# A change to a kernel

A Trainium2 kernel in raw Bass. Each change is traced through the code before it is run; then its result is given, and at the end why.

## The inputs

From the reference program:

~~~python
D_MODEL = 1024
BATCH = 1
SEQ = 512
DEPTH = 1
EPS = 1e-6
NEG_INF = -1e30
FORCE_SCORE = 1e4
N_BRANCH = 3
GMLP_WIDTH = 1024
GMLP_GROUPS = 4
GMLP_GROUP_DIM = GMLP_WIDTH // GMLP_GROUPS
GMLP_CHUNK = 128
NSA_HEADS = 16
NSA_KV_GROUPS = 4
NSA_HEAD_DIM = 64
NSA_HPG = NSA_HEADS // NSA_KV_GROUPS
NSA_Q_WIDTH = NSA_HEADS * NSA_HEAD_DIM
NSA_KV_WIDTH = NSA_KV_GROUPS * NSA_HEAD_DIM
CMP_BLOCK = 32
CMP_STRIDE = 16
CMP_HIDDEN = 256
SEL_BLOCK = 64
SEL_TOP_N = 16
WINDOW = 512
NSA_Q_CHUNK = 64
RNN_WIDTH = 1024
RNN_HEADS = 16
RNN_HEAD_DIM = RNN_WIDTH // RNN_HEADS
CONV_WIDTH = 4
LRU_C = 8.0
D_FF = -(-8 * D_MODEL // (3 * 256)) * 256
IN_SPLITS = (GMLP_WIDTH, GMLP_WIDTH, NSA_Q_WIDTH, 6 * NSA_KV_WIDTH, N_BRANCH * NSA_HEADS, RNN_WIDTH, RNN_WIDTH, N_BRANCH * D_MODEL)
D_IN = sum(IN_SPLITS)
DEPTH_2 = 2
ATT_PATTERNS = ((128, 1), (512, 4), (2048, 16))
N_ATT_GROUPS = 3
ATT_HEADS_PER_GROUP = 4
ATT_HEAD_DIM = 128
ATT_OUT = ATT_HEADS_PER_GROUP * ATT_HEAD_DIM
def setup_inputs(seed=0):
    out = dict(first_inputs(seed))
    for name, value in second_inputs(seed + 1).items():
        if name != "x":
            out[name + "_2"] = value
    return out
def setup_inputs(seed=0):
    import zlib
    import numpy as np
    out = dict(_drawn_inputs(seed))
    spreads = {}
    factors = {'gmlp_ln_g': 2.895,
     'gmlp_ln_b': 3.111,
     'nsa_pe_k': 8.0,
     'rnn_ba': 6.623,
     'rnn_bx': 4.555,
     'norm_w_2': 8.0,
     'b_ada_2': 8.0,
     'ret_gn_w_2': 8.0,
     'final_norm_w_2': 5.71}
    for name, (base, spread) in spreads.items():
        noise = np.random.default_rng([zlib.crc32(name.encode()), seed]).standard_normal(out[name].shape)
        drawn = base * np.exp(spread * noise) if base else spread * noise
        out[name] = __import__('jax').numpy.asarray(drawn.astype(out[name].dtype))
    for name, factor in factors.items():
        out[name] = (out[name] * factor).astype(out[name].dtype)
    return out
~~~

## The kernel

This version passes the check below. Parts that the changes do not touch are left out, as marked.

~~~python
from contextlib import ExitStack
from typing import NamedTuple
import numpy as np
import concourse.bass as bass
from concourse import mybir
ALU = mybir.AluOpType
ACT = mybir.ActivationFunctionType
F32 = mybir.dt.float32
F32R = mybir.dt.float32r
BF16 = mybir.dt.bfloat16
I32 = mybir.dt.int32
AX = mybir.AxisListType.X
P = 128
SEQ = 512
TB = SEQ // P
DM = 1024
KT = DM // P
# ... lines 18 to 29 left out
AH = 4
# ... lines 31 to 36 left out
B_ID, B_CAUSAL, B_D1, B_D2, B_CMP = 0, 128, 256, 1152, 1408
# ... lines 38 to 48 left out
VEC_ROWS = (("rnn_conv_w", V_CONV, 32), ("rnn_conv_b", V_CONVB, 8), ("rnn_ba", V_BA, 8),
# ... lines 50 to 52 left out
class Sets(NamedTuple):
# ... lines 54 to 58 left out
    bank: int
HEAD_SETS = (Sets(0, 1, 1, 0, 1, 7), Sets(0, 1, 0, 1, 0, 3), Sets(1, 0, 0, 1, 0, 3), Sets(1, 0, 1, 1, 1, 4))
# ... lines 61 to 64 left out
    qb, b, n = ((0, 0, 2), (1, 0, 2), (2, 0, 1), (2, 1, 1), (3, 0, 1), (3, 1, 1))[v]
# ... lines 66 to 188 left out
class Chain:
    def __init__(self, eng, sem, turn=0, per=0):
        self.eng, self.sem, self.base, self.per, self.n = eng, sem, turn * per, per, 0
    def put(self, ins):
        ins.then_inc(self.sem, 1)
        self.n += 1
    def sync(self):
        self.eng.wait_ge(self.sem, self.base + self.n)
# ... lines 197 to 199 left out
    def end(self):
        assert not self.per or self.per == self.n, f"{self.sem}: {self.n} steps, not {self.per}"
def build(nc, a):
    ctx = ExitStack()
    with ctx:
        def sb(name, shape, dt=F32):
            return ctx.enter_context(nc.sbuf_tensor(name, shape, dt))
        def sem(name):
            return ctx.enter_context(nc.semaphore(name))
        raw = sb("raw", [P, 2, 4, W])
        w_split = sb("w_split", [P, 2, 2, 4, W], F32R)
        h_act = sb("h_act", [P, 2, KT, SEQ], F32R)
        y_act = sb("y_act", [P, 2, KT, SEQ], F32R)
        y_end = nc.sbuf_base
        def y_home(name, part, kt, tiles, dt):
            return nc.alloc_sbuf_tensor_at(name, [P, tiles, SEQ], dt,
                                           offset=y_end - 4 * SEQ * ((2 - part) * KT - kt))
        y_early = [y_home(f"y_early{part}", part, 0, 3, F32)[:, :, :].rearrange("p a b -> p (a b)")
                   for part in range(2)]
        ks0_hi, ks0_lo = y_home("ks0_hi", 0, 3, 4, F32R), y_home("ks0_lo", 1, 3, 4, F32R)
        ks1_late = [y_home(f"ks1_lo{2 * part}", part, 7, 1, F32R) for part in range(2)]
        stage = sb("stage", [P, 4, SEQ])
        stage_end = nc.sbuf_base
        ks1_hi = nc.alloc_sbuf_tensor_at("ks1_hi", [P, 4, SEQ], F32R, offset=stage_end - 16 * SEQ)
        xres = sb("xres", [P, TB, DM])
        qs1 = nc.alloc_sbuf_tensor_at("qs1", [P, HPG, 2, SEQ], F32R, offset=nc.sbuf_base - 32 * SEQ)
        R0 = sb("R0", [P, 4096])
        R2 = sb("R2", [P, 4096])
        qs0 = nc.alloc_sbuf_tensor_at("qs0", [P, HPG, 2, SEQ], F32R, offset=nc.sbuf_base - 32 * SEQ)
        merged = sb("merged", [P, KT, SEQ])
        merged_end = nc.sbuf_base
        kc = nc.alloc_sbuf_tensor_at("kc", [P, 9, P], F32R, offset=merged_end - 4 * (4096 - 1024))
        cmask = nc.alloc_sbuf_tensor_at("cmask", [P, TB, HPG, 32], BF16, offset=merged_end - 2 * TB * P)
        R5 = sb("R5", [P, 2304])
        R5_end = nc.sbuf_base
        def residue_home(name, tiles, end):
            return nc.alloc_sbuf_tensor_at(name, [P, tiles, SEQ], F32R, offset=end - 4 * tiles * SEQ)
        residue_homes = [(residue_home("res_hi0", 4, y_end - 4 * KT * SEQ), residue_home("res_hi1", 4, stage_end)),
                         (residue_home("res_lo0", 4, y_end), residue_home("res_lo1", 3, R5_end),
                          residue_home("res_lo2", 1, merged_end))]
        residue_tiles = [[t[:, k, :] for t in homes for k in range(t.shape[1])] for homes in residue_homes]
        gate_bc = sb("gate_bc", [P, DM])
        ks1_odd = nc.alloc_sbuf_tensor_at("ks1_lo_odd", [P, 2, SEQ], F32R, offset=nc.sbuf_base - 4 * DM)
        cs_tab = sb("cs_tab", [P, 2, SEQ])
        vecs = sb("vecs", [P, V_END])
# ... lines 245 to 250 stand in the diff
        ident = cf[:, C_ID:C_ID + P]
        ident_b = cb[:, B_ID:B_ID + P]
        mT = merged
        X1 = xres[:, :, :].rearrange("p a b -> p (a b)")
        qs = [qs0, qs1]
# ... lines 256 to 261 stand in the diff
                     for t in (X1[:, 2048:4096], y_early[0][:, 0:1024], y_early[1][:, 0:1024])]
        w1 = [[w1k[:, lp, :] for lp in range(16)],
              [t[:, lp, :] for t in w1v_parts for lp in range(t.shape[1])]]
        kc2 = M1.rearrange("p (a g t) -> p a g t", a=2, g=4)
        flat = [t[:, 0:64 * NCMP].rearrange("p (l g n) -> p l g n", l=16, g=4) for t in (X1, R5)]
        h1_flat = y_early[0][:, 1024:1520]
        h1 = h1_flat.rearrange("p (a h n) -> p a h n", a=2, h=2)
        w2 = y_early[1][:, 1024:1280].rearrange("p (a h n) -> p a h n", a=2, h=2)
        kc_parts = kc[:, 0:8, P - 32:P].rearrange("p (b a) n -> p a b n", a=2)
        kc_hi, kc_lo = kc_parts[:, 0, :, :], kc_parts[:, 1, :, :]
        kc_columns = kc[:, :, :].rearrange("p a n -> p (a n)")
        def key_window(part, b, hp):
            first = P * (2 * b + part) + P - 32 - 32 * hp
            return kc_columns[:, first:first + P]
        Vt = [t.rearrange("p (t n) -> p t n", t=TB) for t in (R5[:, 0:1024], M1[:, 2560:3584])]
        vc = M1[:, 3584:3840].rearrange("p (g n) -> p g n", g=4)
        Pn = M1[:, 0:1536].rearrange("p (s k) -> p s k", s=3)
        PTn = M1[:, 1536:2560].rearrange("p (s k) -> p s k", s=2)
        R0_quarters = R0[:, :].rearrange("p (a n) -> p a n", a=4)
        Pc = R0_quarters[:, :, 0:512].rearrange("p b (a n) -> p b a n", n=32)
        PcT = [R0_quarters[:, 0, 512:1024], R0_quarters[:, 1, 512:1024], R5[:, 1024:1536], R5[:, 1536:2048]]
        gS = R5[:, 2048:2240].rearrange("p (a t n) -> p a t n", a=2, t=TB)
        vt = R0[:, :].rearrange("p (t n) -> p t n", t=TB)
        ln_bc = R2[:, 2048:4096].rearrange("p (a n) -> p a n", a=2)
        ws = gate_bc[:, 0:512].rearrange("p (g s) -> p g s", g=4)
        wsT = gate_bc[:, 512:1024].rearrange("p (g s) -> p g s", g=4)
        bs_bc = gate_bc[:, 0:512].rearrange("p (g s) -> p g s", g=4)
        xrT = X1.rearrange("p (f t) -> p f t", f=KT)
        xcT = R2[:, :].rearrange("p (f t) -> p f t", f=KT)
        rT = R0[:, 0:2048].rearrange("p (f t) -> p f t", f=4)
        iT = R0[:, 2048:4096].rearrange("p (f t) -> p f t", f=4)
        bd = R5[:, 0:2048].rearrange("p (a f n) -> p a f n", a=2, f=KT)
        row0 = R0[:, :].rearrange("p (t n) -> p t n", t=TB)
        gains = R2[:, :].rearrange("p (a n) -> p a n", a=4)
        modulated = M1[:, 0:2048].rearrange("p (k t) -> p k t", k=KT)
        qa = R0[:, 0:1536].rearrange("p (g t) -> p g t", g=NG)
# ... lines 298 to 323 left out
        ada = sb("ada", [P, LAYERS + 1, ADA_COLS])
        norm_w = sb("norm_w", [P, LAYERS + 1, KT])
        mod_cols = sb("mod_cols", [P, 1, ADA_COLS])
# ... lines 327 to 329 left out
        cm = sb("cm", [P, 3, 64])
# ... lines 331 to 336 left out
        raw_in = [sem("raw_in0"), sem("raw_in1")]
        set_free = [sem("set0_free"), sem("set1_free")]
        ada_in = [sem(f"ada_in{n}") for n in range(ADA_PARTS)]
        x_in = [sem(f"x_in{tb}") for tb in range(TB)]
        (w_hi, w_lo, first_half_done, bank_done, staged, stage_used, hi_made, act_lo, params_in,
         w1_in, vecs_ps, vecs_ready, x_ready, xn_ready, ss_ready, gain_in, merged_ready) = [
            sem(n) for n in """w_hi w_lo first_half_done bank_done staged stage_used hi_made act_lo
            params_in w1_in vecs_ps vecs_ready x_ready xn_ready ss_ready gain_in
            merged_ready""".split()]
        (pos_in, ang_ready, cs_ready, lam_exp, lam_ready, cond_ready) = [
            sem(n) for n in "pos_in ang_ready cs_ready lam_exp lam_ready cond_ready".split()]
        (q_hi, q_lo, kc2_ready, k_hi, k_lo, v_ready, zero_ready, flat_ready, h1_ps, h1_ready, kcvc_ps, kc_rounded,
         kcvc_ready, cmp_ps, cmp_sub, cmp_exp, pc_ready, pct_ps, pct_act, pct_dve, s_ready, mx_ready, exp_done, fac_ready, p_ready,
         t_ready, pt_act, pt_dve, o_ps) = [
            sem(n) for n in """q_hi q_lo kc2_ready k_hi k_lo v_ready zero_ready flat_ready h1_ps h1_ready
            kcvc_ps kc_rounded kcvc_ready cmp_ps cmp_sub cmp_exp pc_ready pct_ps pct_act pct_dve s_ready mx_ready exp_done
            fac_ready p_ready t_ready pt_act pt_dve o_ps""".split()]
        (gm_in, bs_in, gm_masked, gv_raw, gv_ready, gv_normed, gvn_ready, gw_ps, gw_ready, mix_ps, y_ready) = [
            sem(n) for n in """gm_in bs_in gm_masked gv_raw gv_ready gv_normed gvn_ready gw_ps gw_ready mix_ps
            y_ready""".split()]
        (rx_ready, xc_ready, bd_zero, bd_in, rg_ps, rg_sig, rg_exp, rg_tanh, rg_sq, h_ready, mo_ready,
         fo_zero, fo_ready, mod_in, ada_used, ada_summed, ada_ps, ada_ready, mod_cols_ready, mod_ps, mod_ready) = [
            sem(n) for n in """rx_ready xc_ready bd_zero bd_in rg_ps rg_sig rg_exp rg_tanh rg_sq h_ready
            mo_ready fo_zero fo_ready mod_in ada_used ada_summed ada_ps ada_ready mod_cols_ready mod_ps mod_ready""".split()]
        residues_ready, ident_in = sem("residues_ready"), sem("ident_in")
        (qk_ready, av_ready, za_ready, a_s, a_mx, a_exp, a_fac, a_p, a_t, a_pta, a_ptd,
         a_o, a_spread, a_swap, a_apart, a_weight) = [sem(n) for n in """qk_ready av_ready za_ready a_s a_mx a_exp
            a_fac a_p a_t a_pta a_ptd a_o a_spread a_swap a_apart a_weight""".split()]
        (ret_in, rprod, rot_ready, vz_ready, rs_ps, am_ready, ro_ps, yr_dve, yr_mul, yr_ready, rtr_ps,
         out_done) = [sem(n) for n in """ret_in rprod rot_ready vz_ready rs_ps am_ready ro_ps
            yr_dve yr_mul yr_ready rtr_ps out_done""".split()]
        (own_start, own_conv, own_scan, own_merge,
         own_layer, own_ret, own_merge_l2, own_merge_c) = [
            sem(n) for n in """dve_start dve_conv dve_scan dve_merge dve_layer dve_ret dve_merge_ret dve_merge_c""".split()]
        var_ready, dev_ready, rstd_ready = sem("var_ready"), sem("dev_ready"), sem("rstd_ready")
        rows_done, full_ready, out_ready = sem("rows_done"), sem("full_ready"), sem("out_ready")
        post_ss, post_var, post_dev = sem("post_ss"), sem("post_var"), sem("post_dev")
        post_half, fo_half, x_half, half_squared = sem("post_half"), sem("fo_half"), sem("x_half"), sem("half_squared")
# ... lines 375 to 380 stand in the diff
            weights = a["weights"]
            for name, lo, rows in VEC_ROWS[:5]:
                sp.dma_start(stage[lo:lo + rows, 0, 0:P], a[name]).then_inc(vec_rows_in, 16)
            sp.wait_ge(x_in[0], 16)
            sp.dma_start(raw[:, 0, 0:2, :].rearrange("p t n -> p (t n)"), weights[0, 0, :, 0:2 * W]).then_inc(raw_pieces[0], 16)
            sp.dma_start(raw[:, 0, 2:4, :].rearrange("p t n -> p (t n)"), weights[0, 0, :, 2 * W:4 * W]
                         ).then_inc(raw_in[0], 16)
            for tb in (2, 3):
                sp.dma_start(xres[:, tb, :], a["x"][0, tb * P:(tb + 1) * P, :]).then_inc(x_in[tb], 16)
            sp.wait_ge(raw_in[0], 16)
            sp.dma_start(raw[:, 1, :, :].rearrange("p t n -> p (t n)"), weights[0, 1]).then_inc(raw_in[1], 16)
            def load_to(first, end):
                with sp.Fori(first, end) as g:
                    for half in range(2):
                        sp.wait_ge(w_lo, 2 * g + half - 1)
                        sp.dma_start(raw[:, half, :, :].rearrange("p t n -> p (t n)"),
                                     weights[bass.ds(g, 1), half, :, :].rearrange("a p n -> (a p) n")
                                     ).then_inc(raw_in[half], 16)
            def load_values(g, panel, heads, lo, width):
                for half in range(2):
                    sp.wait_ge(w_lo, 2 * g + half - 1)
                    for h in range(heads):
                        sp.dma_start(raw[:, half, :, h * width:(h + 1) * width],
                                     weights[panel + h, half, :, :].rearrange("p (k n) -> p k n", k=4)[:, :, lo:lo + width]
                                     ).then_inc(raw_in[half] if h == heads - 1 else raw_pieces[half], 16)
            first = 1
            for l in range(LAYERS):
                for name, h, heads, lo, width in (("v0", 0, AH, 0, P), ("pair0", 0, 2, P, 2 * P), ("pair1", 2, 2, P, 2 * P)):
                    g = at("layer." + name, l).g
                    load_to(first, g)
                    load_values(g, at("layer.head.v", l, h).g, heads, lo, width)
                    first = g + 1
            load_to(first, GROUPS_RUN)
            for tb in range(TB - 1):
                sp.wait_ge(out_ready, tb + 1)
                sp.dma_start(a["out"][0, tb * P:(tb + 1) * P, :], row0[:, tb, :]).then_inc(out_done, 16)
            for n in range(2):
                sp.wait_ge(out_ready, TB + n)
                sp.dma_start(a["out"][0, (TB - 1) * P:, n * W:(n + 1) * W], row0[:, TB - 1, n * W:(n + 1) * W]
                             ).then_inc(out_done, 16)
            sp.wait_ge(out_done, 16 * (TB + 1))
        @block.gpsimd
        def _(pool):
            def load_gain(norm, name):
                pool.dma_start(gains[:, GAIN_SLOT[norm], :], a[name].partition_broadcast(P)).then_inc(gain_in, 16)
            pool.dma_start(cf[:, :], a["const_f"]).then_inc(ident_in, 16)
            for name, lo, rows in VEC_ROWS[5:]:
                pool.dma_start(stage[lo:lo + rows, 0, 0:P],
                               a[name] if name[0] != "g" else a[name].rearrange("(f p) -> f p", p=P)
                               ).then_inc(params_in, 16)
            pool.dma_start(cb[:, :], a["const_b"]).then_inc(params_in, 16)
            pool.dma_start(ada[:, :, :], a["ada_b_columns"]).then_inc(mod_in, 16)
            pool.dma_start(norm_w[:, :, :], a["norm_w_columns"]).then_inc(mod_in, 16)
            pool.dma_start(stage[:, 1, :].bitcast(I32), a["positions_2"].partition_broadcast(P)
                           ).then_inc(pos_in, 16)
            for n, name in enumerate(("nsa_wk2", "nsa_wv2")):
                pool.dma_start(w2[:, n, :, :], a[name].rearrange("(h p) n -> p h n", p=P)
                               ).then_inc(w1_in, 16)
            wv1 = a["nsa_wv1"].rearrange("(l p) n -> p l n", p=P)
            pool.wait_ge(xn_ready, TB)
            pool.dma_start(w1v_parts[1], wv1[:, 8:12, :]).then_inc(w1_in, 16)
            pool.dma_start(w1v_parts[2], wv1[:, 12:16, :]).then_inc(w1_in, 16)
            pool.dma_start(w1v_parts[0], wv1[:, 0:8, :]).then_inc(w1_in, 16)
# ... lines 444 to 449 stand in the diff
                for kvn, v0 in enumerate((V_PEK, V_PEV)):
                    for lp in range(CMP_L // 2):
                        span = kc2[:, kvn, two, 2 * lp:2 * lp + CMP_S * (NCMP - 1) + 1:CMP_S]
                        pe_l = vecs[:, v0 + lp:v0 + lp + 1].unsqueeze(2).to_broadcast([P, 2, NCMP])
                        pool.tensor_tensor(flat[kvn][:, lp, two, :], span, pe_l, ALU.add).then_inc(flat_ready, 1)
            pool.wait_ge(h1_ps, 1)
            pool.memset(Pc[:, :, :, NCMP:32], 0.0).then_inc(zero_ready, 1)
            pool.memset(cmask[:, :, :, :], 0.0).then_inc(zero_ready, 1)
            pool.memset(kc[:, :, :].bitcast(F32), 0.0).then_inc(zero_ready, 1)
            pool.wait_ge(zero_ready, 2)
            masks = cb[:, B_CMP:B_END].rearrange("p (q n) -> p q n", q=TB)
            ones = cf[:, C_ONE:C_ONE + 1].unsqueeze(2).to_broadcast([P, TB, NCMP])
            for hp in range(HPG):
                pool.tensor_tensor(cmask[:, :, hp, 0:NCMP], masks, ones, ALU.mult).then_inc(zero_ready, 1)
            for u in range(UNITS):
                gp, hp, g, qb, b, n = unit(u)
                nk = (qb + 1) * P
                pool.wait_ge(fac_ready, u + 1)
                probs = Pn[:, u % 3, 0:n * nk].rearrange("p (b k) -> p b k", b=n)
                pool.tensor_tensor(probs, probs, nsa_fac[:, u % 4, 0:n].unsqueeze(2).to_broadcast([P, n, nk]), ALU.mult
                                   ).then_inc(p_ready, 1)
            pool.wait_ge(o_ps, 4 * HPG)
            pool.dma_start(ws, a["gmlp_ws"].rearrange("g t s -> t g s")).then_inc(gm_in, 16)
            pool.dma_start(ln_bc[:, 0, :], a["gmlp_ln_g"].partition_broadcast(P)).then_inc(gm_in, 16)
            pool.dma_start(ln_bc[:, 1, :], a["gmlp_ln_b"].partition_broadcast(P)).then_inc(gm_in, 16)
            pool.wait_ge(gm_in, 48)
            pool.tensor_tensor(ws, ws, cf[:, C_TRIL:C_TRIL + P].unsqueeze(1).to_broadcast([P, 4, P]),
                               ALU.mult).then_inc(gm_masked, 1)
            pool.wait_ge(act_lo, at("merge_b.gate", 0).l)
            pool.memset(R5[:, 0:2048], 0.0).then_inc(bd_zero, 1)
            pool.wait_ge(bd_zero, 1)
            for n, name in enumerate(("rnn_wa", "rnn_wx")):
                for two in range(2):
                    lo = two * 64
                    pool.dma_start(bd[lo:lo + 64, n, :, lo:lo + 64],
                                   a[name].rearrange("(f two) i o -> two i f o", two=2)[two]
# ... lines 486 to 510 left out
            with pool.Fori(0, LAYERS) as l:
                pool.wait_ge(act_lo, at("layer.norm", l).l + 2 * KT)
                for kt in range(KT):
                    for part in range(2):
                        source = h_act[:, part, kt, :].bitcast(F32).rearrange("p (i r) -> p r i", r=RES)
                        ones = cf[:, C_ONE:C_ONE + 1].unsqueeze(2).to_broadcast([P, RES, P])
                        pool.tensor_tensor(residue_tiles[part][kt].rearrange("p (r i) -> p r i", r=RES),
                                           source, ones, ALU.mult).then_inc(residues_ready, 1)
                with pool.Fori(0, AH) as h:
                    pool.wait_ge(a_fac, AH * l + h + 1)
                    for probs, share in ((P0_block[0].unsqueeze(1), shares_of[:, 0, 0:1]),
                                         (P0[:, 0:768].rearrange("p (q k) -> p q k", q=TB - 1), shares_of[:, 0, 1:TB]),
                                         (P12, shares_of[:, 1, :])):
                        pool.tensor_tensor(probs, probs, share.unsqueeze(2).to_broadcast(list(probs.shape)), ALU.mult
# ... lines 525 to 550 left out
        def _(act):
# ... lines 552 to 690 left out
            def keys(gp, S):
# ... lines 692 to 701 left out
                for b in range(2):
                    act.wait_ge(bank_done, 4 * c.g + 3 + b)
                    for g in range(2):
                        src = PS[64 * g:64 * g + 64, 4 * S + 2 + b, :]
                        for lo in (0, 64):
                            act.activation(ks[gp][0][2 * b + g][lo:lo + 64, :], src, ACT.Copy).then_inc(k_hi, 1)
                split_hi(c.g + 1, 1)
            def queries(gp):
                c = at("nsa.q", gp)
                split_hi(c.g + 1, 0)
                for hp in range(HPG):
                    act.wait_ge(bank_done, 4 * c.g + hp + 1)
                    for g in range(2):
                        act.activation(qs[gp][64 * g:64 * g + 64, hp, g, :], PS[64 * g:64 * g + 64, hp, :],
# ... lines 716 to 726 left out
            keys(0, 0)
# ... lines 728 to 735 left out
            keys(1, 1)
# ... lines 737 to 745 left out
            for hp in range(HPG):
                last = act.activation(vc[32 * hp:32 * hp + NCMP, :, :],
# ... lines 748 to 757 left out
            def exps(u):
                gp, hp, g, qb, b, n = unit(u)
                nk = (qb + 1) * P
# ... lines 761 to 763 left out
                for k in range(n):
                    last = act.activation(Pn[:, u % 3, k * nk:(k + 1) * nk], PS[:, 4 + u % 2, k * nk:(k + 1) * nk],
# ... lines 766 to 768 left out
            def o_hi(k):
                act.wait_ge(o_ps, k + 1)
                rows = slice(64 * (k % 2), 64 * (k % 2) + 64)
                act.activation(y_act[rows, 0, k // 2, :], PS[rows, 7, :], ACT.Copy).then_inc(hi_made, 1)
# ... lines 773 to 783 left out
            for u in range(UNITS + 2):
                if u < UNITS:
                    gp, hp, g, qb, b, n = unit(u)
# ... lines 787 to 828 left out
            for n in range(2):
                act.wait_ge(mix_ps, 8)
                act.wait_ge(h_ready, 4 * n)
                for i, (to, v0) in enumerate(((rT, V_BA), (iT, V_BX))):
                    for f in range(4):
                        act.wait_ge(rg_ps, 8 * n + 4 * i + f + 1)
                        act.activation(to[:, f, :], PS[:, 4 * i + f, :], ACT.Sigmoid,
# ... lines 836 to 897 left out
            for l in range(LAYERS):
# ... lines 899 to 918 left out
                def queries_keys(name, h, S, to, scale, count, behind=lambda: None, values=None):
# ... lines 920 to 923 left out
                    for g in range(NG):
                        act.wait_ge(bank_done, 4 * c.g + g + 1)
                        src, dst = PS[:, 4 * S + g, :], to[:, g, :]
# ... lines 927 to 936 left out
                def keys(h, behind=lambda: None, values=None):
# ... lines 938 to 944 left out
                def exps(h):
                    it, bank = AH * l + h, 4 * HEAD_SETS[h].s
                    act.wait_ge(a_mx, 2 * it + 1)
                    for r in range(RES):
                        last = act.activation(P12[:, r, :], PS[:, bank + r // 2, r % 2 * 256:r % 2 * 256 + 256], ACT.Exp,
# ... lines 950 to 952 left out
                    for qb in range(TB):
                        lo, width = (qb - 1) % TB * 256, 256 if qb else P
                        last = act.activation(P0_block[qb], PS[:, bank + 2 + lo // W, lo % W:lo % W + width], ACT.Exp,
# ... lines 956 to 961 left out
                keys(0, values=AH)
# ... lines 963 to 965 left out
                keys(1, lambda: pt_evacs(0))
                exps(1)
                queries(2)
                keys(2, lambda: pt_evacs(1), AH + 1)
# ... lines 970 to 972 left out
                keys(3, lambda: pt_evacs(2))
# ... lines 974 to 989 left out
                def transposed(h):
                    it = RH * l + h
                    for b in range(2):
                        act.wait_ge(rtr_ps, 2 * it + b + 1)
                        act.activation(y_act[:, 0, bass.ds(2 * h + b, 1), :], PS[:, 6 + b:7 + b, :],
# ... lines 995 to 1046 left out
        def _(dve):
# ... lines 1048 to 1078 left out
            def modulated_split(own, l, part, kts):
                cols = slice(256 * part, 256 * part + 256)
                before = None
                for kt in list(kts) + [None]:
                    if kt is not None:
                        dve.wait_ge(full_ready, 2 * KT * l + KT * part + kt + 1)
                        own.put(dve.tensor_copy(h_act[:, 0, kt, cols], modulated[:, kt, :]))
                    if before is not None:
                        dve.wait_ge(own_layer, own.n - (kt is not None))
# ... lines 1088 to 1149 left out
            def merge_part(name, sem_own, first, tiles, n, *turns, early=lambda: None, middle=lambda: None,
# ... lines 1151 to 1162 left out
                for j in range(4):
                    dve.wait_ge(bank_done, 4 * c.g + j + 1)
                    dve.wait_ge(staged, c.s - 3 + j)
                    to = merged[:, bass.ds(4 * n + j, 1), :]
                    if first:
                        dve.tensor_tensor(to, PS[:, 4 + j:5 + j, :], stage[:, j:j + 1, :], ALU.mult
                                          ).then_inc(merged_ready, 1)
                    else:
                        own.link(dve.tensor_tensor(stage[:, j, :], PS[:, 4 + j, :], stage[:, j, :], ALU.mult))
                        dve.tensor_tensor(to, to, stage[:, j:j + 1, :], ALU.add).then_inc(merged_ready, 1)
# ... lines 1173 to 1234 left out
            dve.wait_ge(params_in, 16 * (len(VEC_ROWS) - 4))
# ... lines 1236 to 1252 left out
            def keys(gp, S):
                c = at("nsa.k", gp)
                split_lo(c.g + 1, 0)
                for b in range(2):
                    for g in range(2):
                        rows = slice(64 * g, 64 * g + 64)
                        dve.wait_ge(k_hi, 8 * gp + 4 * b + 2 * g + 2)
                        for lo in (0, 64):
                            dve.tensor_tensor(ks[gp][1][2 * b + g][lo:lo + 64, :], PS[rows, 4 * S + 2 + b, :],
                                              ks[gp][0][2 * b + g][rows, :].bitcast(F32), ALU.subtract
# ... lines 1263 to 1265 left out
            def queries(gp):
                c = at("nsa.q", gp)
                split_lo(c.g + 1, 0)
                for hp in range(HPG):
                    for g in range(2):
                        rows, other = slice(64 * g, 64 * g + 64), slice(64 - 64 * g, 128 - 64 * g)
                        dve.wait_ge(q_hi, 8 * gp + 2 * hp + g + 1)
                        dve.scalar_tensor_tensor(qs[gp][other, hp, g, :], PS[rows, hp, :], DH ** -0.5,
                                                 qs[gp][rows, hp, g, :].bitcast(F32), ALU.mult, ALU.subtract
# ... lines 1275 to 1277 left out
            keys(0, 0)
# ... lines 1279 to 1294 left out
            keys(1, 1)
# ... lines 1296 to 1313 left out
            for b in range(4):
                ins = dve.tensor_tensor(Pc_own[:, b], scores[:, b], top[:, b].unsqueeze(2).to_broadcast([P, 16, NCMP]),
                                        ALU.subtract)
            ins.then_inc(cmp_sub, 1)
            def maxima(u):
                gp, hp, g, qb, b, n = unit(u)
                dve.wait_ge(s_ready, u + 1)
# ... lines 1321 to 1324 left out
            def factor(u):
                gp, hp, g, qb, b, n = unit(u)
                these = nsa_fac[:, u % 4, 0:n]
                gate = 3 * (HPG * g + hp) + 1 + b
# ... lines 1329 to 1331 left out
            def o_lo(k):
                dve.wait_ge(hi_made, c.h + k + 1)
                rows = slice(64 * (k % 2), 64 * (k % 2) + 64)
                low(y_act[rows, 1, k // 2, :], PS[rows, 7, :], y_act[rows, 0, k // 2, :])
# ... lines 1336 to 1348 left out
            for b in range(4):
                dve.tensor_tensor(Pc_own[:, b], Pc_own[:, b], shares[:, b].unsqueeze(2).to_broadcast([P, 16, NCMP]),
# ... lines 1351 to 1355 left out
            for u in range(UNITS + 3):
                if u < UNITS:
                    gp, hp, g, qb, b, n = unit(u)
# ... lines 1359 to 1420 left out
            for n in range(2):
                c = at(f"gmlp_u{n}")
                split_lo(c.g + 1, 0)
                for j in range(4):
                    fb = 4 * n + j
                    bs = bs_bc[:, fb // 2, :].unsqueeze(1).to_broadcast([P, TB, P])
# ... lines 1427 to 1432 left out
                for j in range(4):
                    own_split(own, lambda part, fb=4 * n + j: y_act[:, part, fb, :], stage[:, j, :])
# ... lines 1435 to 1454 left out
            for n in range(2):
                c = at(f"rnn_g{n}")
                split_lo(c.g + 1, 0)
                for j in range(4):
# ... lines 1459 to 1461 left out
                    own_split(own, lambda part, fb=fb: y_act[:, part, fb, :], stage[:, j, :])
# ... lines 1463 to 1485 left out
            def up(own, c, S, y0, between=lambda: None):
                split_lo(c.g + 1, 0)
                between()
                for b in range(2):
# ... lines 1490 to 1493 left out
                    own_split(own, lambda part, b=b: y_act[:, part, bass.ds(y0 + b, 1), :], tile)
# ... lines 1495 to 1497 left out
            def ada_panel(own, layer, panel):
                to = ada_acc[:, bass.ds(panel, 1), :]
                for kt in range(KT):
# ... lines 1501 to 1504 left out
                    own.link(dve.tensor_scalar(to, w, cond, None, ALU.mult) if kt == 0 else
                             dve.scalar_tensor_tensor(to, w, cond, to, ALU.mult, ALU.add))
# ... lines 1507 to 1586 left out
            att.put(dve.tensor_copy(to_residue.rearrange("p (a j) -> p a j", a=TB),
                                    by_four.unsqueeze(1).to_broadcast([P, TB, 32])))
            att.link(dve.tensor_copy(to_natural.rearrange("p (j r) -> p j r", r=RES),
                                     by_quarter.unsqueeze(2).to_broadcast([P, 32, RES])))
            for l in range(LAYERS):
                skip(at("layer.za", l))
                def softmax(h):
                    it, bank = AH * l + h, 4 * HEAD_SETS[h].s
                    four = [P, 2, RES, TB]
                    dve.wait_ge(a_s, 2 * it + 1)
                    dve.reduce_max(stats[:, 1, 0, :], PS[:, bank:bank + 2, :].rearrange("p b (r k) -> p (b r) k", k=256),
                                   AX, negate=True).then_inc(a_mx, 1)
                    dve.wait_ge(a_s, 2 * it + 2)
                    banded = PS[:, bank + 2:bank + 4, :].rearrange("p b k -> p (b k)")
# ... lines 1601 to 1604 left out
                    dve.tensor_tensor(spread, stats.rearrange("p s k a -> p s (k a)").unsqueeze(3).to_broadcast([P, 2, 8, 4]),
                                      pick.unsqueeze(2).to_broadcast([P, 2, 8, 4]), ALU.mult).then_inc(a_spread, 1)
                    dve.wait_ge(a_swap, it + 1)
                    for x in range(2):
                        att.put(dve.tensor_tensor(chosen[:, x].rearrange("p k a b -> p k b a"),
                                                  PS[:, bank, 32 * x:32 * x + 32].rearrange("p (k a b) -> p k b a", k=2, a=4),
                                                  pick[:, x, :].unsqueeze(1).unsqueeze(1).to_broadcast(four), ALU.mult))
# ... lines 1612 to 1625 left out
                def output(h):
# ... lines 1627 to 1633 left out
                    att.link(dve.tensor_tensor(ya, PS[:, sets.bank, :], zs[:, h, :], ALU.mult))
                    dve.sem_inc(set_free[sets.o], 1)
                    own_split(att, lambda part: y_act[:, part, h, :], ya)
                    dve.sem_inc(y_ready, 1)
                def keys(h, between):
# ... lines 1639 to 1646 left out
                keys(1, lambda: output(0))
                softmax(1)
                skip(at("layer.q2", l))
                keys(2, lambda: output(1))
# ... lines 1651 to 1653 left out
                keys(3, lambda: output(2))
# ... lines 1655 to 1658 left out
                def query_key(h, middle=lambda: None):
# ... lines 1660 to 1665 left out
                    for b in range(2):
# ... lines 1667 to 1669 left out
                        for k, (bank, tab) in enumerate(((0, cos), (1, sin), (1, cos), (0, sin))):
                            dve.tensor_tensor(Am[:, k, :], PS[:, 2 * b + bank, :], tab, ALU.mult
# ... lines 1672 to 1701 left out
                def transposed(h):
                    c = at("layer.ret.tr", l, h)
                    for b in range(2):
                        to = bass.ds(2 * h + b, 1)
                        dve.wait_ge(hi_made, c.h + b + 1)
                        low(y_act[:, 1, to, :], PS[:, 6 + b:7 + b, :], y_act[:, 0, to, :])
# ... lines 1708 to 1778 left out
        def _(pe):
            def mm(out, lhsT, rhs, start, stop):
                return pe.matmul(out, lhsT, rhs, start=start, stop=stop, skip_group_check=True)
# ... lines 1782 to 1787 left out
            def dense(c, S, tile, feat=True, n=4, width=W, kph=(4, 4), wait=True, bank0=0, lows=None, each_low=None,
# ... lines 1789 to 1804 left out
                for i, (half, j, k) in enumerate(order):
# ... lines 1806 to 1811 left out
                    if each_low is not None and j == 0:
                        pe.wait_ge(act_lo, each_low + kt + 1)
                    for x, (wp, ap) in enumerate(passes):
                        first, final = kt == 0 and x == 0, kt == total - 1 and x == 2
                        out = PS[:, 4 * S + bank0 + j, 0:width]
                        if feat:
                            last = mm(out, tile.w(w_split[:, wp, half, k, :], j), tile.a(ap, kt, j), first, final)
                        else:
                            last = mm(out, tile.a(ap, kt, j), w_split[:, wp, half, k, 0:width], first, final)
# ... lines 1821 to 1839 left out
            H, Y = feat_of(h_act), feat_of(y_act)
# ... lines 1841 to 1857 left out
            def first_group(c, norm, rows):
                pe.wait_ge(set_free[0], c.u0)
                for part in range(2):
                    cols = slice(256 * part, 256 * part + 256)
                    steps = [(0, j, k) for k in range(4) for j in range(4)] + [(1, j, k) for j in range(4) for k in range(4)]
                    for i, (half, j, k) in enumerate(steps):
# ... lines 1864 to 1868 left out
                        for x, (wp, ap) in enumerate(((0, 0), (0, 1), (1, 0))):
                            last = mm(PS[:, j, cols], w_split[:, wp, half, k, j * P:(j + 1) * P], h_act[:, ap, kt, cols],
# ... lines 1871 to 1891 left out
            for i in range(2):
# ... lines 1893 to 1899 left out
                if i == 0:
                    pe.wait_ge(params_in, 16 * (len(VEC_ROWS) - 4))
# ... lines 1902 to 1910 left out
            for kvn in range(2):
                for hh in range(2):
                    for lp in range(16):
                        last = mm(PS[:, 4, (2 * kvn + hh) * 124:(2 * kvn + hh + 1) * 124],
# ... lines 1915 to 1919 left out
            for hh in range(2):
                mm(PS[0:64, 5, 0:128].rearrange("p (g n) -> p g n", n=32)[:, :, 0:NCMP], w2[:, 0, hh, :], h1[:, 0, hh, :], hh == 0, hh == 1)
            for g in range(4):
                for hh in range(2):
                    last = mm(PS[0:NCMP, 6, g * 64:(g + 1) * 64], h1[:, 1, hh, g * NCMP:(g + 1) * NCMP],
# ... lines 1925 to 1929 left out
                for n in range(2):
                    yield from dense(at("gmlp_v").plus(C(g=n, u0=n)), 0, Hr, feat=False)
            filled = filler()
            def fill(n):
                for _ in range(n):
                    next(filled)
            att = at("att")
            fill(FILL_START[0])
            pe.wait_ge(set_free[1], att.u1)
            pe.wait_ge(kcvc_ready, 2)
            pe.wait_ge(q_lo, 16)
            pe.wait_ge(k_lo, 16)
            pe.wait_ge(zero_ready, 3 + HPG)
            for gp in range(2):
                for g in range(2):
                    b = 2 * gp + g
                    for qb in range(TB):
                        mm(PS[:, 4 + b, qb * P:(qb + 1) * P], cmask[:, qb, :, :].rearrange("p h n -> p (h n)"), ident_b,
                           qb == 0, False)
                    for hp in range(HPG):
                        for keys in range(2):
                            last = mm(PS[:, 4 + b, :], key_window(keys, b, hp), qs[gp][:, hp, g, :], False, True)
                    last.then_inc(cmp_ps, 1)
            fill(FILL_START[1])
            for b in range(4):
                if b % 2:
                    pe.wait_ge(pct_dve, (b + 1) // 2)
                else:
                    pe.wait_ge(pct_act, b // 2 + 1)
                for qb in range(TB):
                    last = pe.transpose(PS[:, 4 + b, qb * P:(qb + 1) * P], PcT[b][:, qb * P:(qb + 1) * P], ident)
            last.then_inc(cmp_ps, 1)
            def scores(u):
                gp, hp, g, qb, b, n = unit(u)
                if u < 2:
                    pe.wait_ge(cmp_sub, 1)
# ... lines 1966 to 1979 stand in the diff
                gp, hp, g, qb, b, n = unit(u)
                pe.wait_ge(p_ready, u + 1)
                if u:
                    transposed(u - 1)
                else:
                    pe.wait_ge(pct_act, 4)
                for k in range(n * (qb + 1)):
                    last = pe.transpose(PS[:, 6, k * P:(k + 1) * P], Pn[:, u % 3, k * P:(k + 1) * P], ident)
                last.then_inc(t_ready, 1)
            def cmp_transposes(b):
                pe.wait_ge(pc_ready, b + 1)
                if b == 2:
                    pe.wait_ge(pct_act, 3)
                if b == 3:
                    pe.wait_ge(pct_dve, 3)
                for qb in range(TB):
                    last = pe.transpose(PS[:, 6 + b % 2, qb * P:(qb + 1) * P],
                                        Pc[:, b, HPG * qb:HPG * (qb + 1), :], ident)
                last.then_inc(pct_ps, 1)
            def values(u):
                gp, hp, g, qb, b, n = unit(u)
                if u % 6 == 0:
                    rows = slice(32 * hp, 32 * hp + NCMP)
                    mm(PS[64 * g:64 * g + 64, 7, :], vc[rows, 2 * gp + g, :], PcT[2 * gp + g][rows, :], True, False)
                    if u:
                        pe.wait_ge(act_lo, att.l + u // 6)
                transposed(u)
                nk = (qb + 1) * P
                for k in range(n):
                    for kb in range(qb + 1):
                        last = mm(PS[:, 7, qb * P:(qb + 1) * P], Vt[gp][:, kb, (b + k) * P:(b + k + 1) * P],
                                  PTn[:, u % 2, k * nk + kb * P:k * nk + (kb + 1) * P], False, True)
# ... lines 2012 to 2017 stand in the diff
            pe.wait_ge(zero_ready, 1)
            cmp_transposes(0)
            cmp_transposes(1)
            fill(FILL_START[4])
            cmp_transposes(2)
            cmp_transposes(3)
            fill(FILL_START[5])
            pe.wait_ge(pct_dve, 4)
            for u in range(UNITS):
                if u + 2 < UNITS:
                    scores(u + 2)
                fill((FILL[u] + 1) // 2)
                transposes(u)
                fill(FILL[u] // 2)
                if u:
                    values(u - 1)
            values(UNITS - 1)
            fill(FILL_GROUPS * FILL_SIZE - sum(FILL_START) - sum(FILL))
            for _ in filled:
                pass
            c = at("rnn_x")
            group(c, 0, H)
            pe.wait_ge(act_lo, att.l + 16)
            group(c.plus(C(g=1)), 1, H)
            merge("merge_b")
            def spatial_weights():
                pe.wait_ge(gm_masked, 1)
                pe.wait_ge(set_free[1], at("gmlp_w").u1)
                for g in range(4):
                    last = pe.transpose(PS[:, 4, g * P:(g + 1) * P], ws[:, g, :], ident)
                last.then_inc(gw_ps, 1)
            for n in range(2):
                c = at(f"gmlp_u{n}")
                group(c, 0, H, between=lambda: None if n else spatial_weights())
                pe.wait_ge(set_free[1], c.u1)
                pe.wait_ge(gw_ready, 1)
                pe.wait_ge(gvn_ready, 2 * TB)
                for j in range(4):
                    fb = 4 * n + j
                    for tb in range(TB):
                        last = mm(PS[:, 4 + j, tb * P:(tb + 1) * P], vt[:, tb, fb * P:(fb + 1) * P],
# ... lines 2059 to 2061 left out
            for n in range(2):
                c = at("merge_a.rg", n)
                for i in range(2):
                    pe.wait_ge(set_free[i], (c.u0, c.u1)[i])
                    for f in range(4):
                        fb = 4 * n + f
                        pe.wait_ge(xc_ready, fb + 1)
                        mm(PS[:, 4 * i + f, :], bd[:, i, fb, :], xcT[:, fb, :], True, True).then_inc(rg_ps, 1)
# ... lines 2070 to 2077 left out
            Yr = rows_of(y_act, block_rows)
            def group_with_columns(c, layer):
                for n, _ in enumerate(dense(c, 1, Yr, feat=False, lows=(c.l - 4, c.l))):
# ... lines 2081 to 2086 left out
                    ins = mm(PS[:, 0, col:col + 1], ada_acc[:, col // 4, col % 4 * P:(col % 4 + 1) * P],
# ... lines 2088 to 2109 left out
            for l in range(LAYERS):
# ... lines 2111 to 2114 left out
                def scores(h):
# ... lines 2116 to 2118 left out
                    for r in range(RES):
                        bank, lo = 4 * S + r // 2, r % 2 * 256
                        mm(PS[:, bank, lo:lo + 256], ident_b, cb[:, B_D2:B_D2 + 256], r % 2 == 0, False)
                        for g in (1, 2):
                            last = mm(PS[:, bank, lo + (g - 1) * P:lo + g * P], qa[:, g, r * P:(r + 1) * P],
                                      ka[:, g, r * P:(r + 1) * P], False, True)
                    last.then_inc(a_s, 1)
                    causal = cb[:, B_CAUSAL:B_CAUSAL + P]
                    for qb in (1, 2, 3, 0):
                        bank, lo = 4 * S + 2 + (qb - 1) % TB // 2, (qb - 1) % 2 * 256
                        if qb:
                            mm(PS[:, bank, lo:lo + P], causal, ident_b, lo == 0, False)
                            lo += P
                        mm(PS[:, bank, lo:lo + P], ident_b, causal, False, False)
                        first = max(qb - 1, 0) * P
                        lo = (qb - 1) % 2 * 256
                        last = mm(PS[:, bank, lo:lo + (qb + 1) * P - first], qa[:, 0, qb * P:(qb + 1) * P],
                                  ka[:, 0, first:(qb + 1) * P], False, True)
                    last.then_inc(a_s, 1)
                def swap(h):
                    bank = 4 * HEAD_SETS[h].s
                    pe.wait_ge(a_spread, AH * l + h + 1)
                    mm(PS[:, bank, 0:32], to_natural, spread[:, 1].rearrange("p a b -> p (a b)"), True, True)
                    mm(PS[:, bank, 32:64], to_residue, spread[:, 0].rearrange("p a b -> p (a b)"), False, True
# ... lines 2143 to 2153 left out
                def values(h):
                    it, bank = AH * l + h, HEAD_SETS[h].bank
                    pe.wait_ge(av_ready, VALUE_TILES * l + (2 if h < 2 else 3) * TB)
                    out = PS[:, bank, :]
                    mine = slice(h * P, (h + 1) * P)
                    natural = [(0, 0)] + [(qb - 1 + k, qb) for qb in range(1, TB) for k in range(2)]
                    for n, (kb, qb) in enumerate(natural):
                        if n % 4 == 0:
                            pe.wait_ge(*((a_ptd, 2 * it + 1) if n else (a_pta, 2 * it + 1)))
                        mm(out[:, qb * P:(qb + 1) * P], v_natural[kb][:, mine], PTa[n // 4][:, n % 4 * P:(n % 4 + 1) * P], n == 0, False)
                    for r in range(RES):
                        if r % 2 == 0:
                            pe.wait_ge(a_ptd if r else a_pta, 2 * it + 2)
                        for g in range(2):
                            lo = (h % 2 * 2 + g) * P
                            slot = r % 2 * 2 + g
                            last = mm(out.rearrange("p (i r) -> p r i", r=RES)[:, r, :], v_residue[r][:, lo:lo + P],
# ... lines 2171 to 2193 left out
                def modulation():
                    free("mod", 1)
                    pe.wait_ge(mod_cols_ready, l + 1)
                    for kt in range(KT):
                        col = mod_cols[:, 0, 2 * KT + kt:2 * KT + kt + 1]
                        last = mm(PS[:, 4 + kt // 4, kt % 4 * P:(kt % 4 + 1) * P], col.to_broadcast([P, P]), ident, True, True)
                    last.then_inc(mod_ps, 1)
                def head(h):
# ... lines 2202 to 2206 left out
                    for j in range(TB):
                        for x in range(2):
                            last = mm(PS[:, j, 0:SEQ - j * P], rq[:, 2 + x, j * P:(j + 1) * P],
# ... lines 2210 to 2212 left out
                    for tb in range(TB):
                        pe.wait_ge(am_ready, TB * it + tb + 1)
                        for j in range(tb + 1):
                            last = mm(PS[:, 6 + tb // 2, tb % 2 * RD:(tb % 2 + 1) * RD],
# ... lines 2217 to 2236 left out
def panels(inp):
    out = np.zeros((TOTAL.g, 2, P, 4, W), np.float32)
    def put(g, w, cols, k0=0, kts=KT):
        n = 0
        for half, k in enumerate((4, kts - 4) if kts > 4 else (2, 2)):
            to = 0
            for lo, width in cols:
                rows = w[(k0 + n) * P:(k0 + n + k) * P, lo:lo + width]
                out[g, half, :, 0:k, to:to + width] = rows.reshape(k, P, width).transpose(1, 0, 2)
                to += width
            n += k
    w_in, kv = inp["w_in"][0], IN_OFF["kv"]
    for gp in range(2):
# ... lines 2250 to 2294 left out
def constants():
# ... lines 2296 to 2299 left out
    b[:, B_CAUSAL:B_CAUSAL + P] = np.where(k <= q, 0.0, NEG)
# ... lines 2301 to 2355 left out
~~~

## The check

Each version is built for the chip and then run in the instruction-level simulator with its race detector on. The run must end, and the outputs must be finite and agree with the reference within bounds. A version can fail by a data race, a semaphore race, a deadlock, NaN or inf, wrong values, a read of memory that it has not written, or a refusal by the build. The simulator fills memory that was never written with NaN and refuses most reads of bytes that still belong to an earlier tile. The race detector takes semaphore waits and drains, with what follows from them, as order. Queue order serves between TensorE's matmuls and transposes, except in the row-tile case below; on another engine it does not order a compute instruction's write after an earlier compute instruction's read, whatever the distance. It also counts as data races, when nothing orders them, two engines on one PSUM bank and 32-partition quadrant, reads included; two matmuls from different row tiles of one tiling mode into one bank and quadrant; and two Pool instructions in which different Q7 cores both read or both write the same 16 partitions, the cores being counted from each operand's start partition. A wait on an engine's compute instruction covers its earlier compute instructions. Most reads of SBUF or PSUM bytes last written under another tensor's name are refused, padding included.

## Change 1, to the kernel above

~~~diff
--- before.py
+++ after.py
@@ -245,6 +245,7 @@
         cb = sb("cb", [P, B_END], BF16)
         cf = sb("cf", [P, C_END])
         small = sb("small", [P, 97])
+        edge = sb("edge", [P, 2 * P], BF16)
         PS = ctx.enter_context(nc.psum_tensor("PS", [P, 8, W], F32))
         def two_banks(bank):
             return PS[:, bank:bank + 2, :].rearrange("p b (a n) -> p (b a) n", n=RD)
@@ -256,6 +257,8 @@
         ks = [[[t[:, k, :] for k in range(4)] for t in (ks0_hi, ks0_lo)],
               [[ks1_hi[:, k, :] for k in range(4)],
                [ks1_late[0][:, 0, :], ks1_odd[:, 0, :], ks1_late[1][:, 0, :], ks1_odd[:, 1, :]]]]
+        ks_pairs = [[[t[:, g:g + 3:2, :] for g in range(2)] for t in (ks0_hi, ks0_lo)],
+                    [[ks1_hi[:, g:g + 3:2, :] for g in range(2)], [None, ks1_odd[:, :, :]]]]
         M1 = merged[:, :, :].rearrange("p a b -> p (a b)")
         w1k = R0[:, :].rearrange("p (l n) -> p l n", l=16)
         w1v_parts = [t.rearrange("p (l n) -> p l n", n=HID)
@@ -375,6 +378,7 @@
         raw_pieces, vec_rows_in, first_hi = [sem("raw_pieces0"), sem("raw_pieces1")], sem("vec_rows_in"), sem("first_hi")
         x_back, stats_done = sem("x_back"), sem("stats_done")
         root_in, root_ready = sem("root_in"), sem("root_ready")
+        edge_ready = sem("edge_ready")
         block = ctx.enter_context(nc.Block())
         @block.sync
         def _(sp):
@@ -444,6 +448,9 @@
             pool.wait_ge(rows_done, KT)
             pool.dma_start(w1k, a["nsa_wk1"].rearrange("(l p) n -> p l n", p=P)).then_inc(w1_in, 16)
             pool.wait_ge(vecs_ready, 1)
+            pool.wait_ge(params_in, 16 * (len(VEC_ROWS) - 4))
+            pool.memset(edge[:, 0:P], 0.0).then_inc(edge_ready, 1)
+            pool.tensor_copy(edge[:, P:2 * P], cb[:, B_CAUSAL:B_CAUSAL + P]).then_inc(edge_ready, 1)
             for gp in range(2):
                 pool.wait_ge(kc2_ready, gp + 1)
                 two = slice(2 * gp, 2 * gp + 2)
@@ -1966,14 +1973,21 @@
                 else:
                     pe.wait_ge(exp_done, u - 1)
                 nk = (qb + 1) * P
-                for k in range(n):
-                    for part in range(2):
-                        mm(PS[:, 4 + u % 2, k * nk:(k + 1) * nk], qs[gp][:, hp, g, qb * P:nk],
-                           ks[gp][part][2 * (b + k) + g][:, 0:nk], k == 0 and part == 0, False)
-                for k in range(n):
-                    last = mm(PS[:, 4 + u % 2, (k + 1) * nk - P:(k + 1) * nk], ident_b,
-                              cb[:, B_CAUSAL:B_CAUSAL + P], False, True)
-                last.then_inc(s_ready, 1)
+                bank = PS[:, 4 + u % 2, 0:n * nk]
+                for part in range(2):
+                    if n == 2 and ks_pairs[gp][part][g] is not None:
+                        mm(bank.rearrange("p (b k) -> p b k", b=2), qs[gp][:, hp, g, qb * P:nk],
+                           ks_pairs[gp][part][g][:, :, 0:nk], part == 0, False)
+                    else:
+                        for k in range(n):
+                            mm(bank[:, k * nk:(k + 1) * nk], qs[gp][:, hp, g, qb * P:nk],
+                               ks[gp][part][2 * (b + k) + g][:, 0:nk], part == 0 and k == 0, False)
+                if n == 2:
+                    masked = bank.rearrange("p (b k) -> p b k", b=2)[:, :, nk - P:nk]
+                    mask = cb[:, B_CAUSAL:B_CAUSAL + P].unsqueeze(1).to_broadcast([P, 2, P])
+                else:
+                    masked, mask = bank[:, nk - 2 * P:nk], edge[:, :]
+                mm(masked, ident_b, mask, False, True).then_inc(s_ready, 1)
             def transposed(u):
                 pe.wait_ge(pt_dve if u % 2 else pt_act, u // 2 + 1)
             def transposes(u):
@@ -2012,6 +2026,7 @@
                 if u % 6 == 5:
                     last.then_inc(o_ps, 1)
             fill(FILL_START[2])
+            pe.wait_ge(edge_ready, 2)
             scores(0)
             scores(1)
             fill(FILL_START[3])
~~~

### Trace

1. The diff, hunk by hunk.
- Hunk 1: new SBUF tensor `edge`, [128, 256] bf16, 512 bytes per partition.
- Hunk 2: `ks_pairs`, views [P, 2, SEQ] of `ks0_hi`, `ks0_lo`, `ks1_hi` with step 2 on the tile index; for gp=1, part=1 the entries are `None` and `ks1_odd`.
- Hunk 3: new semaphore `edge_ready`.
- Hunk 4: Pool waits on `params_in`, then memsets `edge[:, 0:P]` and copies the causal block of `cb` into `edge[:, P:2*P]`, each +1 on `edge_ready`.
- Hunk 5: `scores(u)` on TensorE, banks 4 and 5: paired key matmuls when n=2, one mask matmul per unit, `s_ready` +1.
- Hunk 6: `pe.wait_ge(edge_ready, 2)` before `scores(0)`.

2. The views. `g:g + 3:2` gives tiles 0, 2 for g=0 and 1, 3 for g=1. The old index `2 * (b + k) + g` with b=0 and k=0, 1 gives g and 2+g. `unit` pairs n=2 only with b=0: `(0, 0, 2), (1, 0, 2)`. For gp=1, part=1, `ks[1][1]` is `[ks1_late[0], ks1_odd[:, 0], ks1_late[1], ks1_odd[:, 1]]`. With g=1 the tiles are 1 and 3, which are `ks1_odd[:, 0]` and `ks1_odd[:, 1]`, exactly `ks1_odd[:, :, :]`. With g=0 the tiles lie in two tensors, and `None` sends the code to the per-k loop. Each view keeps the tensor name under which `keys` wrote `ks[gp][...]`. The step of 2 tiles is 1024 elements inside a row of 2048, well under the 16-bit step limit that the Trainium skill gives in "SBUF — State Buffer".

3. The key matmuls, run by hand.
- v=0: qb=0, n=2, nk=128, bank columns 0:256. Output [128, 2, 128], moving [128, 2, 128]; k=0 goes to 0:128, k=1 to 128:256, as before.
- v=1: qb=1, nk=256, columns 0:512. 512 fp32 columns fill one bank and do not exceed it.
- v=2, 3: qb=2, n=1, nk=384, one matmul per part.
- v=4, 5: qb=3, nk=512, one matmul per part.

The stationary operand `qs[gp][:, hp, g, qb * P:nk]` is unchanged. The moving operand is F32R as before, with inner runs of 128 or 256 contiguous elements.

4. Do the accumulate flags still give part 0 + part 1? The Trainium skill, "PSUM — Partial Sum Buffer", states that a start matmul clears the written-bits of the whole bank and sets those of its own columns; later matmuls add where the bit is set and overwrite where it is clear.
- Both parts paired: part 0 has start True and writes all n·nk columns; part 1 adds.
- gp=1, g=0, n=2: part 0 uses `ks1_hi` paired with start True; part 1 goes through the loop with `part == 0 and k == 0` False twice, and both k ranges add onto set bits.
- n=1: part 0, k=0 starts; part 1 adds.

Exactly one start per unit, and it is the first matmul issued into the bank. All are full 128-row matmuls on the TensorE queue, which the check accepts as order.

5. The mask matmul. For n=2, `masked` is columns nk−128:nk of each half: 0:128 and 128:256 for qb=0, 128:256 and 384:512 for qb=1. The old ranges `(k + 1) * nk - P:(k + 1) * nk` are the same numbers. The moving operand is the causal block repeated by a step of 0 with count 2, shape [128, 2, 128], equal to the output shape. The operand's later dims stay within the partition row of `cb`. The Trainium skill does not say whether a moving operand may carry a step of 0. The printed kernel has a stride-0 operand on TensorE only as a stationary one (`col.to_broadcast([P, P])`), and a strided PSUM output in layer `values`; neither settles the moving case, so a small build risk is carried forward.

For n=1, `masked` is 128:384 for qb=2 and 256:512 for qb=3, width 256, matching `edge[:, :]`. `ident_b` times `edge` adds 0 to the first 128 columns and the causal block to the last 128. Those columns have bits set by step 4, so zero is added rather than written, and the scores there survive. `edge` and `ident_b` are both bf16. `s_ready` still rises once per unit, on the last matmul, so `dve.wait_ge(s_ready, u + 1)` keeps its counts for every u.

6. Who writes `edge` before TensorE reads it? Pool writes both halves under the name `edge`, columns 0:128 and 128:256, which cover the tensor. Each increments `edge_ready` by 1; the total is 2, and `pe.wait_ge(edge_ready, 2)` needs both, so no choice of increments exists. The wait precedes `scores(0)`; the first read is in unit v=2, later on the same queue. Nothing writes `edge` again.

7. Is the Pool read of `cb` ordered after its DMA? `params_in` is incremented by `VEC_ROWS[5:]`, len−5 DMAs, and by the `cb` DMA, len−4 in all, each 16. The first five rows go to `vec_rows_in`. The new wait `16 * (len(VEC_ROWS) - 4)` is the full total, so all have landed, and it matches the constant in the DVE and PE waits. Pool issued these DMAs itself earlier, with no wait in front of them, so the wait is always met.

8. The Pool neighbours and the Q7 rule. The check counts a race when different cores both read or both write the same 16 partitions. The memset and the copy both start at partition 0 with 128 partitions, so each core handles its own 16, and their bytes are disjoint. The instruction before is a DMA issue; the ones after are the `flat` adds on `kc2`, `vecs`, also started at partition 0 and on other tensors. The later Pool read `cb[:, B_CMP:B_END]` uses the same core mapping. Other engines only read `cb` in the printed lines. Both operands of the copy are SBUF, which Pool may touch.

9. Can the new PE wait close a cycle? Pool reaches the memset after `xn_ready`, `rows_done`, `vecs_ready` and `params_in`. PE has already passed `pe.wait_ge(zero_ready, 3 + HPG)` earlier, and those Pool increments come after the `edge` instructions in Pool's program. The `edge` instructions wait on nothing further, so `edge_ready` reaches 2.

10. The removed block held no waits. The waits on `cmp_sub` and `exp_done` above it remain and still guard banks 4 and 5 against ScalarE's `exps` reads.

11. Space. `edge` adds 512 bytes after `small`. The `alloc_sbuf_tensor_at` offsets that are printed were all taken before it. The total cannot be formed, since `W`, `V_END`, `B_END` and `C_END` are left out.

12. Weighing. Indices, columns and start flags reproduce the old sums; no printed line gives a race, a hang or an unwritten read. The riskiest new access is TensorE's read of `edge`, written by Pool, and `pe.wait_ge(edge_ready, 2)` closes it, with the `params_in` wait closing the source. What stays open is a build refusal, for the stride-0 moving operand or for SBUF space, and no printed line shows either. The forecast is a pass.

Verdict before the run: it passes the check (chance of passing: 82 in 100).

### Result

The version passed the check. It also gave the right result on a Trainium2 chip.

## Why change 1 passed

A near version read memory that it had not written, or went out of bounds:

~~~text
RuntimeError: Attempt to read data for sbuf tensor y_act (id: 9) accessed memory that's potentially conflicting with
  - ks1_lo0_53 (line 215, 
~~~

From that version to this one:

~~~diff
--- before.py
+++ after.py
@@ -259,5 +259,5 @@
                [ks1_late[0][:, 0, :], ks1_odd[:, 0, :], ks1_late[1][:, 0, :], ks1_odd[:, 1, :]]]]
         ks_pairs = [[[t[:, g:g + 3:2, :] for g in range(2)] for t in (ks0_hi, ks0_lo)],
-                    [[ks1_hi[:, g:g + 3:2, :] for g in range(2)], [y_act[:, :, KT - 1, :], ks1_odd[:, :, :]]]]
+                    [[ks1_hi[:, g:g + 3:2, :] for g in range(2)], [None, ks1_odd[:, :, :]]]]
         M1 = merged[:, :, :].rearrange("p a b -> p (a b)")
         w1k = R0[:, :].rearrange("p (l n) -> p l n", l=16)
@@ -1976,7 +1976,11 @@
                 bank = PS[:, 4 + u % 2, 0:n * nk]
                 for part in range(2):
-                    keys = ks_pairs[gp][part][g][:, :, 0:nk] if n == 2 else ks[gp][part][2 * b + g][:, 0:nk]
-                    to = bank.rearrange("p (b k) -> p b k", b=2) if n == 2 else bank
-                    mm(to, qs[gp][:, hp, g, qb * P:nk], keys, part == 0, False)
+                    if n == 2 and ks_pairs[gp][part][g] is not None:
+                        mm(bank.rearrange("p (b k) -> p b k", b=2), qs[gp][:, hp, g, qb * P:nk],
+                           ks_pairs[gp][part][g][:, :, 0:nk], part == 0, False)
+                    else:
+                        for k in range(n):
+                            mm(bank[:, k * nk:(k + 1) * nk], qs[gp][:, hp, g, qb * P:nk],
+                               ks[gp][part][2 * (b + k) + g][:, 0:nk], part == 0 and k == 0, False)
                 if n == 2:
                     masked = bank.rearrange("p (b k) -> p b k", b=2)[:, :, nk - P:nk]
~~~

The riskiest place is the paired moving operand for gp=1, part=1, g=0. Its two key tiles are `ks1_late[0]` and `ks1_late[1]`, the tensors "ks1_lo0" and "ks1_lo2", which `y_home` places over part 0 and part 1, kt=7, of `y_act`. DVE's `keys` writes them through `ks[gp][1][2 * b + g]`, that is under those two names.

The near version paired them as `y_act[:, :, KT - 1, :]`. The addresses are the same, but the name differs. The check's stated rule refuses a read of bytes last written under another tensor's name, and the message names that pair: a read of `y_act` conflicting with `ks1_lo0_53`. The reader is likely the part=1 score matmul with n=2; the message does not name the instruction. This is a rule of the check; no chip run of the near version is shown.

This version puts `None` in that slot, and `if n == 2 and ks_pairs[gp][part][g] is not None` sends the case to the loop over k, which reads each tile under its writer's name. There `part == 0 and k == 0` is False, so both matmuls add onto the paired part 0 result. The other views slice `ks0_hi`, `ks0_lo`, `ks1_hi` and `ks1_odd`, the names `keys` writes.

The trace in hindsight. Step 2 decided it: it found that the g=0 tiles lie in two tensors, that `None` selects the per-k loop, and that each view keeps its writer's name. Step 4 closed the start flags. Two details are wrong, without effect on the verdict. Step 10 has both waits guard against ScalarE's `exps`, but `cmp_sub` is raised by DVE's subtraction, `ins.then_inc(cmp_sub, 1)`, so for units 0 and 1 that wait orders TensorE after DVE; only `exp_done` concerns `exps`. Step 3's inner runs of 128 or 256 hold for n=2 only; for n=1 they are 384 or 512.

Step 12 ranked the `edge` read as riskiest, while the near version broke at the aliased key pair. The result settles the two open doubts: the step-0 moving mask of step 5 builds and gave the right result on the chip, and the 512 bytes of step 11 fit. Steps 2, 7 and 11 rested partly on left-out lines: the rest of `unit`, all `params_in` increments, and the sizes.

To carry over. When several matmuls are merged into one over a paired view in a kernel that aliases SBUF with `alloc_sbuf_tensor_at`, check that the view carries the tensor name under which those bytes were last written. Tiles that a matmul reads and that were written under two names need separate reads, or writes under one name, to pass this check.
